# A change to a kernel

A Trainium2 kernel in raw Bass. Each change is traced through the code before it is run; then its result is given, and at the end why.

## The inputs

From the reference program:

~~~python
D_MODEL = 1024
BATCH = 1
SEQ = 256
DEPTH = 2
BLOCK_Q = 128
EPS = 1e-6
NEG = -1e30
D_FF = 2816
MLA_HEADS = 8
MLA_Q_RANK = 256
MLA_KV_RANK = 128
MLA_NOPE = 64
MLA_ROPE = 32
MLA_V = 64
ROPE_THETA = 10000.0
SWA_HEADS = 8
SWA_KV_HEADS = 2
SWA_HD = 64
SWA_WINDOW = 128
NSA_HEADS = 8
NSA_KV_HEADS = 2
NSA_HD = 64
NSA_CMP_LEN = 32
NSA_CMP_STRIDE = 16
NSA_CMP_HIDDEN = 128
NSA_SEL_LEN = 64
NSA_TOPK = 16
NSA_WINDOW = 512
NSA_FORCE = 1e4
DIFF_HEADS = 4
DIFF_HD = 64
N_BUCKETS = 32
MAX_DIST = 128
N_BIAS_HEADS = SWA_HEADS + NSA_HEADS + DIFF_HEADS
N_BRANCH = 4
BRANCH_W = 512
IN_COLS = sum(COL_SIZES)
N_MIXERS = 2
N_ATTN_LAYERS = (DEPTH + 1) // 2
N_RET_LAYERS = DEPTH // 2
NORM_EPS = 1e-6
N_NORMS = 6
DILATED_GROUPS = ((128, 1), (512, 4), (2048, 16))
N_GROUPS = len(DILATED_GROUPS)
H_A = 16
DH_A = 64
D_A = H_A * DH_A
ATTN_IN_COLS = N_GROUPS * 3 * D_A
BLK = 64
NEG_INF = -1e30
NUM_BUCKETS = 32
REL_MAX_DISTANCE = 1024
H_R = 4
DK_R = D_MODEL // H_R
D_V = H_R * DV_R
def setup_inputs(seed=0):
    out = dict(first_inputs(seed))
    for name, value in second_inputs(seed + 1).items():
        if name != "x":
            out[name + "_2"] = value
    return out
def setup_inputs(seed=0):
    import zlib
    import numpy as np
    out = dict(_drawn_inputs(seed))
    spreads = {}
    factors = {'mla_q_norm': 5.474, 'swa_sinks': 3.882}
    for name, (base, spread) in spreads.items():
        noise = np.random.default_rng([zlib.crc32(name.encode()), seed]).standard_normal(out[name].shape)
        drawn = base * np.exp(spread * noise) if base else spread * noise
        out[name] = jnp.asarray(drawn.astype(out[name].dtype))
    for name, factor in factors.items():
        out[name] = (out[name] * factor).astype(out[name].dtype)
    return out
~~~

## The kernel

This version passes the check below. Parts that the changes do not touch are left out, as marked.

~~~python
from contextlib import ExitStack
import math
import numpy as np
import concourse.bass as bass
from concourse import mybir
F32 = mybir.dt.float32
BF16 = mybir.dt.bfloat16
F32R = mybir.dt.float32r
ALU = mybir.AluOpType
ACT = mybir.ActivationFunctionType
AX_X = mybir.AxisListType.X
P = 128
SEQ = 256
TT = SEQ // P
D = 1024
KD = D // P
DEPTH = 2
D_FF = 2816
FT = D_FF // P
EPS = 1e-6
NEG = -1e30
SLOT = 3072
NS = 4
A_COLS = 384
T_PER_SLOT = SLOT // D
MLA_H, NOPE, ROPE, MLA_V = 8, 64, 32, 64
# ... lines 27 to 31 left out
N_BUCKETS, MAX_DIST = 32, 128
# ... lines 33 to 37 left out
T_SQ, T_SK, T_NQ, T_CMP, T_KS, T_KW, T_DQ, T_DK, N_T = 0, 4, 5, 9, 11, 12, 13, 17, 21
# ... lines 39 to 45 left out
C_FFN = FT
C_T = N_T // T_PER_SLOT
C_A = 4
C_WO = 3
T_SLOTS = [4, 5, 7, 8, 10, 12, 13]
S_MLA, S_W1, S_W1_2, S_MERGE_0, S_MERGE_1, S_GATE_0, S_MERGE_3, S_GATE_1, S_BRANCH_2, S_WO = 6, 9, 11, 14, 18, 22, 23, 27, 29, 31
C_MIX = S_WO + C_WO
C_LAYER = 2 * C_FFN + C_MIX
TILE_ORDER = ([T_CMP, T_CMP + 1] + [T_SQ + n for n in range(4)] + [T_SK] + [T_NQ + n for n in range(4)]
              + [T_KS, T_KW] + [T_DQ + n for n in range(4)] + [T_DK + n for n in range(4)])
C_DIL = 3 * 8 + C_WO
C_RET_QK, C_RET_V, C_RET_O = 6, 16, 6
C_RET = C_RET_QK + C_RET_V + C_RET_O
N_SLOTS = DEPTH * C_LAYER + 4 * C_FFN + C_DIL + C_RET
# ... lines 60 to 68 left out
SPLIT_SLOTS = [c for c in range(N_SLOTS) if SLOT_KIND[c] != RAW]
SPLIT_INDEX = {c: k for k, c in enumerate(SPLIT_SLOTS)}
def _bucket_5(dist):
    n = np.maximum(dist, 0)
    half = N_BUCKETS // 2
# ... lines 74 to 76 left out
def _bucket_2(rel):
    half, exact = NB2 // 2, NB2 // 4
# ... lines 79 to 126 left out
def build(nc, stream, x_rows, norm_gT_2, gains_2, table_2, pick_2, ret_const, decay, norm_gT, mla_gT, sinks, posT, lam, subln, table_1, consts, flip_dram, pick_1, out):
    ctx = ExitStack()
    with ctx:
        def sb(name, shape, dt=F32):
            return ctx.enter_context(nc.sbuf_tensor(name, shape, dt))
        def sem(name):
            return ctx.enter_context(nc.semaphore(name))
        ring = sb("ring", [P, NS, SLOT])
        ring_offset = nc.sbuf_base - NS * SLOT * 4
        ring_lo = nc.alloc_sbuf_tensor_at("ring_lo", [P, NS, SLOT], F32R, offset=ring_offset, align_bytes=32)
        ring_hi = sb("ring_hi", [P, 2, SLOT], F32R)
        h = sb("h", [P, TT, D])
        xn = sb("xn", [P, TT, D])
        uT = sb("uT", [P, KD, 2, SEQ], F32R)
        uTh, uTl = uT[:, :, 0, :], uT[:, :, 1, :]
        hid_hi = sb("hid_hi", [P, 2, SEQ], F32R)
        hid_lo = sb("hid_lo", [P, 2, SEQ], F32R)
# ... lines 144 to 151 left out
        norm_g = sb("norm_g", [P, DEPTH, 3, KD])
# ... lines 153 to 159 left out
        h_sq = sb("h_sq", [P, TT])
        r_tok = sb("r_tok", [P, TT])
        y_sq = sb("y_sq", [P, TT, 2])
# ... lines 163 to 169 stand in the diff
        lg = sb("lg", [P, 5, 8])
        stats = sb("stats", [P, 4, 6])
# ... lines 172 to 183 left out
        ident = at["ident"]
# ... lines 185 to 195 left out
        mT_2 = flatY[:, 0:KD * SEQ].rearrange("p (k t) -> p k t", k=KD)
# ... lines 197 to 218 left out
        gain_rows = [gains[:, n, :] for n in range(5)] + [flatY[:, 2048:3072], flatY[:, 3072:4096]]
        flatM = mlaT_all[:, :, :].rearrange("p a b -> p (a b)")
        mT = flatM[:, 0:2048].rearrange("p (k t) -> p k t", k=KD)
# ... lines 222 to 247 left out
        yT_2 = flatM[:, :].rearrange("p (k t) -> p k t", k=16)
# ... lines 249 to 252 left out
        ps = ctx.enter_context(nc.psum_tensor("ps", [P, 8, 512], F32))
        vecs_2 = nc.dram_tensor("bias_vectors_2", (16, NV_2), F32, kind="Internal").ap()
        vecs = nc.dram_tensor("bias_vectors", (21, 512), F32, kind="Internal").ap()
        weights_in = [sem(f"weights_in_{s}") for s in range(NS)]
# ... lines 257 to 267 left out
        dve_chain = sem("dve_chain")
        h_in = sem("h_in")
        part_ready = sem("part_ready")
        h_ready = sem("h_ready")
        final_added = sem("final_added")
# ... lines 273 to 279 stand in the diff
        perm_ready = sem("perm_ready")
        y_squared = sem("y_squared")
        y_mean = sem("y_mean")
        ry_ready = sem("ry_ready")
# ... lines 284 to 296 left out
        hi_ready = sem("hi_ready")
        lo_ready = sem("lo_ready")
# ... lines 299 to 325 left out
        stored_2 = sem("stored_2")
# ... lines 327 to 376 left out
        block = ctx.enter_context(nc.Block())
        H_DMAS = 4
# ... lines 379 to 384 stand in the diff
        MIX_2 = [C_DIL, C_RET]
        HEADS_2 = 16
        NS2 = HEADS_2
        def layer_slot_2(i):
            return C2 + i * (2 * C_FFN + C_DIL)
        PIECES_DIL = 2 * (N_T + TT * C_A + 8 + MLA_H)
        PIECES_RET = PIECES_DIL + 8 * 8
        RET_PIECES = [("qk", t) for t in range(16)]
        for hh in range(RH):
            RET_PIECES += [("row", hh, n) for n in range(8)] + [("turn", hh - 1, n) for n in range(2) if hh]
        RET_PIECES += [("turn", RH - 1, n) for n in range(2)]
        def ret_piece(*what):
# ... lines 397 to 404 stand in the diff
            if n < 6:
                q = qkD[:, b, n, :]
                return (bass.AP(tensor=q.tensor, offset=q.offset + P - 1, ap=[q.ap[0], [P, 2], [-1, P]]),
                        bank[:, 0:SEQ], HD ** -0.5)
            return vD[:, b, n - 6, :], bank[:, 0:A_COLS], n - 6
        def dilated_out(hp):
# ... lines 411 to 417 stand in the diff
            if what[0] == "turn":
                k = 4 * hh + 2 * n
                return yT_2[:, k:k + 2, :].rearrange("p k t -> p (k t)"), bank, None
            a, tt = n // 2, n % 2
            return (None, (hh, a, tt), bank)
# ... lines 423 to 509 left out
        def piece_copied(n):
            mine = sum(ON_ACT[:n + 1])
            return (piece_act_out, mine) if ON_ACT[n] else (piece_dve_out, n + 1 - mine)
# ... lines 513 to 548 left out
        def high(c):
            return ring_hi[:, SPLIT_INDEX[c] % 2, :]
# ... lines 551 to 585 left out
        def done_retention(g, take):
            c0 = layer_slot_2(1) + C_FFN
            end = c0 + C_RET_QK + C_RET_V
            what = RET_PIECES[g - PIECES_RET]
# ... lines 590 to 595 left out
        def _(sp):
# ... lines 597 to 606 left out
            with sp.Fori(1, rounds) as r:
                for s in range(NS):
                    sp.wait_ge(ring_used, r * NS + (s + 1 - NS))
                    load(stream[bass.ds(r * NS + s, 1), :, :].rearrange("o p n -> (o p) n"), s)
            for c in range(rounds * NS, N_SLOTS):
                sp.wait_ge(ring_used, c + 1 - NS)
                load(stream[c, :, :], c % NS)
        @block.tensor
        def _(pe):
            pending = [0]
            def weights(c, i=None):
                v = 16 * (c // NS + 1)
                pe.wait_ge(weights_in[c % NS], v if i is None else 16 * i + v)
            def slot(c):
                return ring[:, c % NS, :]
            def low(c):
                return ring_lo[:, c % NS, :]
            def split_weights(c, i=None):
                v = SPLIT_INDEX[c] + 1
                pe.wait_ge(lo_ready, v if i is None else NS * i + v)
# ... lines 627 to 635 left out
            def mm(out_, lhsT, rhs, start, stop, **kw):
                m = pe.matmul(out_, lhsT, rhs, start=start, stop=stop, **kw)
                if pending[0]:
                    m.then_inc(ring_used, pending[0])
                    pending[0] = 0
                return m
            def norm(p, banks):
                if p == 0:
# ... lines 644 to 650 stand in the diff
                            last = pe.transpose(ps[:, banks[kp], j * SEQ + tt * P:j * SEQ + tt * P + P],
                                                h[:, tt, k * P:(k + 1) * P], ident)
                            if pending[0]:
                                last.then_inc(ring_used, pending[0])
# ... lines 655 to 667 stand in the diff
                            cols, bank = slice(part * D + k * P, part * D + (k + 1) * P), ps[:, 4 + 2 * (t % 2) + part, :]
                            mm(bank, high(c)[:, cols], uT[:, k, :, :].rearrange("p a t -> p (a t)"), k == 0, False,
                               skip_group_check=True)
                            last = mm(bank[:, 0:SEQ], low(c)[:, cols], uTh[:, k, :], False, k == KD - 1,
                                      skip_group_check=True)
                    last.then_inc(gu_ready, 1)
# ... lines 674 to 699 stand in the diff
                        down(c0 + t, t, i)
                gate_up(c0 + FT - 1, FT - 1)
                down(c0 + FT - 2, FT - 2)
                down(c0 + FT - 1, FT - 1, None, True)
            def piece_bank(l, what, n):
                before = piece_before(what, n)
                if before is not None:
                    pe.wait_ge(*piece_copied(piece(l, *before)))
                return ps[:, PIECES[PIECE_INDEX[what, n]][2], :]
            def rows(l, p):
                c0 = mix_slot(l)
                for a in range(C_A):
# ... lines 712 to 715 left out
                    for ks in ((range(5), range(5, KD)) if a < 2 else (range(KD),)):
                        if ks[0] == 5:
                            pe.wait_ge(lo_back, 2 * l + a + 1)
                        for tt in range(TT):
                            for k in ks:
                                if a == 0 and tt == 0:
                                    pe.wait_ge(uT_dve_ready, KD * p + k + 1)
# ... lines 723 to 741 left out
            def tile(l, t):
                c = mix_slot(l) + T_SLOTS[t // T_PER_SLOT]
                split_weights(c)
                bank = piece_bank(l, "tile", t)
# ... lines 746 to 763 left out
            def mla_up(l):
# ... lines 765 to 769 left out
                for n in range(4):
                    bank, tt, half = piece_bank(l, "up", n), n // 2, n % 2
# ... lines 772 to 775 left out
                for n in range(4, 8):
                    bank, tt, half = piece_bank(l, "up", n), (n - 4) // 2, n % 2
# ... lines 778 to 780 left out
            def mla_heads(l, first):
# ... lines 782 to 784 left out
                for n in range(first, first + 4):
                    bank = piece_bank(l, "head", n)
# ... lines 787 to 931 left out
            def merge(l, m):
                b, ct, gate, branch, offset, o = merge_parts(m)
                c, bank = mix_slot(l) + offset, ps[:, 7 - m % 2, :]
                if m < 2:
                    pe.wait_ge(*piece_copied(piece(l, "tile", N_T - 2 + m)))
# ... lines 937 to 946 left out
                if branch:
                    if ct == 0:
                        pe.wait_ge(branch_in, COPIES_LAYER * l + COPIES_OF_BRANCH[b])
                    for k in range(4):
                        last = mm(bank[:, SEQ:2 * SEQ], slot(c)[:, o + k * P:o + (k + 1) * P], yT[b if b < 2 else 3 - b][:, k, :],
                                  k == 0, k == 3)
                last.then_inc(gb_ready, 1)
                if m == N_MERGE - 1 or merge_parts(m + 1)[4] != offset:
                    pending[0] += 1
# ... lines 956 to 985 stand in the diff
                    last = stationary_weights(bank[:, 0:SEQ], c, slice(t * D + k * P, t * D + (k + 1) * P), k,
                                              k == 0, k == KD - 1)
                last.then_inc(piece_ready, 1)
            def row_piece(g, c, tt):
                bank = piece_bank_2(g)
# ... lines 991 to 1002 left out
            def dilated_pieces(c0, hp, ns, p):
                for n in ns:
                    g = PIECES_DIL + 8 * hp + n
                    c = c0 + 3 * hp + (n // 3 if n < 6 else 2)
# ... lines 1007 to 1016 stand in the diff
                        root_row(p, 5)
                    if hp == 0 and n == 3:
                        pe.wait_ge(row_ready, p + 1)
                        for tt in range(TT):
                            last = pe.matmul(ps[:, 4, tt:tt + 1], r_row[0:1, tt * P:(tt + 1) * P], ones[0:1, 0:1],
# ... lines 1022 to 1025 left out
            def dilated_scores(s):
                hp, qt = s // 2, s % 2
                b = hp % 2
                if qt == 0:
                    pe.wait_ge(*piece_copied(PIECES_DIL + 8 * hp + 5))
# ... lines 1031 to 1051 left out
            def dilated_values(s):
                hp, qt = s // 2, s % 2
                b = hp % 2
                if qt == 0:
                    for g in (PIECES_DIL + 8 * hp + 6, PIECES_DIL + 8 * hp + 7):
                        pe.wait_ge(*piece_copied(g))
                    if hp >= 2:
                        pe.wait_ge(stored_2, hp - 1)
# ... lines 1060 to 1066 left out
            def dilated(c0, p):
                dilated_pieces(c0, 0, range(8), p)
                for s in range(NS2 + 1):
# ... lines 1070 to 1073 left out
                    hp = s // 2 + 1
                    if hp < 8:
                        dilated_pieces(c0, hp, range(4 * (s % 2), 4 * (s % 2) + 4), p)
# ... lines 1077 to 1083 stand in the diff
                    for a in range(4):
                        c = c0 + C_RET_QK + 4 * hh + a
                        split_weights(c)
                        for tt in range(TT):
                            row_piece(pc[0], c, tt)
                            pc[0] += 1
                        pending[0] += 1
                def turn(hh):
                    pe.wait_ge(ret_head, hh + 1)
                    for n in range(2):
                        bank = piece_bank_2(pc[0])
# ... lines 1095 to 1100 left out
                        pc[0] += 1
                for t in range(16):
                    c = c0 + t // 3
# ... lines 1104 to 1113 stand in the diff
                    if t % 3 == 2 or t == 15:
                        pending[0] += 1
# ... lines 1116 to 1124 left out
                def inner_values(hh):
                    for n in (6, 7):
                        pe.wait_ge(*piece_copied(ret_piece("row", hh, n)))
                    if hh == RH - 1:
                        for n in range(2):
                            pe.wait_ge(*piece_copied(ret_piece("turn", hh - 1, n)))
                    pe.wait_ge(ret_inner, hh + 1)
                    for d in range(2):
                        for it in range(TT):
                            js = [j for j in range(TT) if (j <= it if d == 0 else j >= it)]
                            for j in js:
                                last = mm(ps[:, ret_banks(hh) + 2 * d + it, :], inner[:, d, j, it * P:(it + 1) * P],
# ... lines 1137 to 1143 stand in the diff
                    if hh:
                        turn(hh - 1)
                    if hh == RH - 1:
                        for n in range(2):
                            pe.wait_ge(*piece_copied(ret_piece("turn", 0, n)))
                        project(range(0, 4))
                    inner_values(hh)
                for n in range(2):
                    pe.wait_ge(*piece_copied(ret_piece("turn", RH - 2, n)))
                project(range(4, 12))
                turn(RH - 1)
                for n in range(2):
                    pe.wait_ge(*piece_copied(ret_piece("turn", RH - 1, n)))
# ... lines 1157 to 1193 left out
        def _(act):
            def take_high(c):
                act.wait_ge(weights_in[c % NS], 16 * (c // NS + 1))
                if SPLIT_INDEX[c] >= 2:
                    act.wait_ge(ring_used, emptied_before(c))
                act.activation(split_part(c, high(c)), split_part(c, ring[:, c % NS, :]), ACT.Copy)\
                    .then_inc(hi_ready, 1)
            def take_high_back(c):
# ... lines 1202 to 1220 stand in the diff
                        return v if i is None else NS * i + v
                    v, c = FT * f + g + 1, c0 + g
                    if i is not None:
# ... lines 1224 to 1226 left out
                    act.activation(high(c)[:, 2 * D:3 * D], ring[:, c % NS, 2 * D:3 * D], ACT.Copy).then_inc(down_hi, 1)
# ... lines 1228 to 1233 left out
                    act.activation(hid_hi[:, g % 2, :], prod[:, g % 2, :], ACT.Copy).then_inc(hid_hi_ready, 1)
                    if c + 2 < N_SLOTS:
                        c += 2
                        w = 16 * (c // NS + 1)
                        act.wait_ge(weights_in[c % NS], w if i is None else 16 * i + w)
                        act.activation(high(c)[:, 0:2 * D], ring[:, c % NS, 0:2 * D], ACT.Copy).then_inc(hi_ready, 1)
# ... lines 1240 to 1246 left out
            def square_outputs(q):
                for n in range(4):
                    act.wait_ge(part_ready, 4 * q + n + 1)
                    act.activation(ps[:, 4 + n, :], ps[:, n, :], ACT.Square, scale=D ** -0.5,
                                   accum_out=y_sq[:, n // 2, n % 2:n % 2 + 1]).then_inc(y_squared, 1)
# ... lines 1252 to 1265 left out
            def dilated(c0):
# ... lines 1267 to 1272 left out
                for s in range(NS2 + 1):
# ... lines 1274 to 1279 left out
                    if s < NS2:
                        for j in range(2):
                            x = small[:, 2 * (s % 2) + j, :]
                            act.wait_ge(max_2_ready, 2 * s + j + 1)
                            act.activation(probs[:, j, :], biased_2[:, j, :], ACT.Exp, bias=x[:, 2:3],
                                           accum_out=x[:, 4:5]).then_inc(exp_2_done, 1)
# ... lines 1286 to 1289 left out
                    hp = s // 2 + 1
# ... lines 1291 to 1378 left out
            def exps(l, t):
# ... lines 1380 to 1382 left out
                for j, u in enumerate(UNITS[2 * t:2 * t + 2]):
# ... lines 1384 to 1387 left out
                    last = act.activation(p[:, P:3 * P], x[:, P:3 * P], ACT.Exp, bias=s[:, 1, j, 1:2],
                                          accum_out=s[:, 2, j, 1:2])
# ... lines 1390 to 1453 left out
            for n in range(4):
                tt, cols = n // 2, slice(512 * (n % 2), 512 * (n % 2) + 512)
                act.wait_ge(final_added, n + 1)
                act.activation(xn[:, tt, cols], h[:, tt, cols], ACT.Square, scale=D ** -0.5,
                               accum_out=y_sq[:, tt, n % 2:n % 2 + 1]).then_inc(y_squared, 1)
            for i in range(DEPTH):
# ... lines 1460 to 1467 left out
                else:
                    act.wait_ge(r_ready, 7 + 3 * i + 1)
# ... lines 1470 to 1477 left out
        def _(dve):
            chain = [0]
            def link(ins):
                chain[0] += 1
                ins.then_inc(dve_chain, 1)
                dve.wait_ge(dve_chain, chain[0])
            def take_low(c):
                dve.wait_ge(hi_ready, SPLIT_INDEX[c] + 1)
                dve.tensor_tensor(split_part(c, ring_lo[:, c % NS, :]), split_part(c, ring[:, c % NS, :]),
                                  split_part(c, high(c).bitcast(F32)), ALU.subtract).then_inc(lo_ready, 1)
            def take_low_back(c):
# ... lines 1489 to 1495 stand in the diff
                    hi = uTh[:, k, :].bitcast(F32)
                    if residues:
                        hi = hi.rearrange("p (r j) -> p j r", r=4)
                    dve.scalar_tensor_tensor(dst, src, gain[:, k:k + 1], hi, ALU.mult,
# ... lines 1500 to 1511 stand in the diff
                dve.wait_ge(row_psum, p + 1)
                src = ps[:, bank, 0:SEQ]
                if residues:
                    dve.tensor_copy(r_row[:, :].rearrange("p (r j) -> p j r", r=4),
                                    src.rearrange("p (j r) -> p j r", r=4)).then_inc(row_ready, 1)
                else:
                    dve.tensor_copy(r_row[:, :], src).then_inc(row_ready, 1)
                dve.wait_ge(row_ready, p + 1)
            def ffn(f, c0, p):
                def tile(g, i=None):
                    def later(v):
                        return v if i is None else NS * i + v
                    v, c = FT * f + g + 1, c0 + g
                    dve.wait_ge(down_hi, later(v))
# ... lines 1526 to 1532 stand in the diff
                    dve.wait_ge(gu_summed, later(v))
                    dve.tensor_tensor(gu[:, g % 2, :, :], gu[:, g % 2, :, :],
                                      r_row[:, :].rearrange("p (a c) -> p a c", a=1).to_broadcast([P, 2, SEQ]),
                                      ALU.mult).then_inc(gu_scaled, 1)
                    dve.wait_ge(silu_ready, later(v))
                    dve.tensor_tensor(prod[:, g % 2, :], sil[:, g % 2, :], gu[:, g % 2, 1, :],
                                      ALU.mult).then_inc(prod_ready, 1)
# ... lines 1540 to 1546 stand in the diff
                                          high(c)[:, 0:2 * D].bitcast(F32), ALU.subtract).then_inc(lo_ready, 1)
                tile(0)
                tile(1)
                with dve.Fori(0, (FT - 6) // NS) as i:
                    for t in range(NS):
                        tile(2 + t, i)
# ... lines 1553 to 1561 stand in the diff
                dve.wait_ge(y_squared, 4 * j + 2 * tt + 2)
                dve.scalar_tensor_tensor(y_sq[:, tt, 0:1], y_sq[:, tt, 0:1], EPS, y_sq[:, tt, 1:2], ALU.add,
                                         ALU.add).then_inc(y_mean, 1)
            def add_normed(q, gain, factor):
# ... lines 1566 to 1580 stand in the diff
                dve.wait_ge(piece_ready, g + 1)
                dst, src, factor = where(g)
                if factor is None:
# ... lines 1584 to 1590 left out
            def dilated(p):
                copy_row(p, 5, True)
                for n in range(8):
                    copy_2(PIECES_DIL + n, dilated_copy)
                    done_dilated(n, take_low)
                    if n == 3:
                        dve.wait_ge(perm_psum, 1)
                        dve.tensor_copy(r_tok[:, :], ps[:, 4, 0:TT]).then_inc(perm_ready, 1)
                later = []
                for s in range(NS2):
                    hp, qt = s // 2, s % 2
# ... lines 1602 to 1718 left out
                copies("turn", RH - 1)
            def final_norm():
# ... lines 1721 to 1731 stand in the diff
                dst, src = place
                dve.wait_ge(piece_ready, piece(l, what, n) + 1)
                dve.tensor_copy(dst, src).then_inc(piece_dve_out, 1)
# ... lines 1735 to 1755 left out
            def lambdas():
# ... lines 1757 to 1761 left out
                for l in range(DEPTH):
                    dve.tensor_reduce(nlam[:, l, 2:4], lam_prod[:, 2 * l:2 * l + 2, :],
                                      AX_X, ALU.add).then_inc(lam_sums, 1)
# ... lines 1765 to 1971 left out
            def attention(l):
# ... lines 1973 to 1977 left out
                def add(i):
# ... lines 1979 to 2005 left out
            def decay_rates():
                dve.wait_ge(decay_exp, 1)
                link(dve.tensor_scalar(lg[:, 2, :], lg[:, 1, :], -1.0, 1.0, ALU.mult, ALU.add))
                dve.tensor_scalar(lg[:, 4, :], lg[:, 2, :], -1.0, 1.0, ALU.mult, ALU.add).then_inc(decay_one_minus, 1)
# ... lines 2010 to 2017 left out
            dve.memset(ones[:, :], 1.0).then_inc(filled, 1)
# ... lines 2019 to 2022 left out
            dve.tensor_copy(vec_sb[0:13, 512:1024], ps[0:13, 2, :]).then_inc(vec_copied, 1)
            for c in range(2):
# ... lines 2025 to 2034 stand in the diff
                    take_low(layer_slot(l + 1) - C_FFN + j)
                add_output(3 * l + 1, 0.5, h_ready)
                if l == DEPTH - 1:
                    dve.memset(flatM[32:33, NV_2:NV_2 + 48], NEG).then_inc(table_2_masked, 1)
                norm(3 * l + 2, norm_g[:, l, 2, :])
                ffn(2 * l + 1, layer_slot(l + 1) - C_FFN, 3 * l + 2)
                add_output(3 * l + 2, 0.5, h_ready if l + 1 < DEPTH else final_added)
# ... lines 2042 to 2051 stand in the diff
                else:
                    retention(10)
                for j in range(2):
# ... lines 2055 to 2060 left out
        def _(pool):
            def inv_root(n_cols, needs, count, signals):
                pool.wait_ge(needs, count)
                pool.tensor_tensor(rsq[:, 0:n_cols], ssq[:, 0:n_cols], half_neg[:, 0:n_cols],
                                   ALU.pow).then_inc(signals, 1)
            def root(p):
                pool.wait_ge(h_mean, p + 1)
                pool.tensor_tensor(r_tok[:, :], h_sq[:, :], half_neg[:, 0:TT], ALU.pow).then_inc(r_ready, 1)
# ... lines 2069 to 2141 left out
                inv_root(4, ret_moments, hh + 1, ret_inv)
            output_roots(5)
            root(11)
            output_roots(6)
            for tt in range(TT):
                pool.wait_ge(h_ready, 4 * 11 + 2 * tt + 2)
                pool.dma_start(out[tt * P:(tt + 1) * P, :], h[:, tt, :]).then_inc(x_stored, 16)
            pool.wait_ge(x_stored, 32)
def lam_init(l):
    return 0.8 - 0.6 * math.exp(-0.3 * l)
def _tiles(w):
    k, n = w.shape
    return w.reshape(k // P, P, n // P, P).transpose(2, 1, 0, 3)
def pack_stream(x):
# ... lines 2156 to 2162 left out
        for part, w in enumerate((wg, wu)):
# ... lines 2164 to 2180 left out
    def row_form(w):
        nonlocal c
        for n in range(0, w.shape[1], A_COLS):
            part = w[:, n:n + A_COLS].reshape(KD, P, -1).transpose(1, 0, 2)
# ... lines 2185 to 2290 left out
~~~

## The check

Each version is built for the chip and then run in the instruction-level simulator with its race detector on. The run must end, and the outputs must be finite and agree with the reference within bounds. A version can fail by a data race, a semaphore race, a deadlock, NaN or inf, wrong values, a read of memory that it has not written, or a refusal by the build. The simulator fills memory that was never written with NaN and refuses most reads of bytes that still belong to an earlier tile.

## Change 1, to the kernel above

~~~diff
--- before.py
+++ after.py
@@ -163,7 +163,6 @@
         r_y = sb("r_y", [P, TT])
         ones = sb("ones", [P, P])
         r_row = sb("r_row", [P, SEQ])
-        diag = sb("diag", [P, TT, P])
         half_neg = sb("half_neg", [P, 8])
         small = sb("small", [P, 4, 14])
         norm_g2 = sb("norm_g2", [P, DEPTH, 3, KD])
@@ -273,7 +272,6 @@
         h_squared = sem("h_squared")
         h_mean = sem("h_mean")
         r_ready = sem("r_ready")
-        diag_ready = sem("diag_ready")
         row_psum = sem("row_psum")
         row_ready = sem("row_ready")
         perm_psum = sem("perm_psum")
@@ -379,6 +377,8 @@
         PARAM_DMAS = 6
         def layer_slot(l):
             return l * C_LAYER
+        def bank_order(q):
+            return (0, 2, 1, 3) if q < 5 else (0, 1, 2, 3)
         def mix_slot(l):
             return l * C_LAYER + C_FFN
         C2 = DEPTH * C_LAYER
@@ -397,8 +397,14 @@
             return PIECES_RET + RET_PIECES.index(what)
         def ret_banks(hh):
             return 1 if hh + 1 < RH else 4
+        def piece_psum_2(g):
+            n = g - (PIECES_DIL if g < PIECES_RET else PIECES_RET)
+            return ps[:, n - 2 if n in (2, 3) else 6 + g % 2, :]
+        def piece_before_2(g):
+            n = g - (PIECES_DIL if g < PIECES_RET else PIECES_RET)
+            return None if n < 4 else g - 4 if n < 6 else g - 2
         def dilated_copy(g):
-            n, bank = (g - PIECES_DIL) % 8, ps[:, 6 + g % 2, :]
+            n, bank = (g - PIECES_DIL) % 8, piece_psum_2(g)
             b = ((g - PIECES_DIL) // 8) % 2
             if n < 6 and n % 2:
                 return qkD[:, b, n, :], bank[:, 0:SEQ], 1.0
@@ -411,7 +417,7 @@
             return (mT_2[:, hp, :].rearrange("p (j r) -> p r j", r=4),
                     ps[:, 4 + hp % 2, 0:SEQ].rearrange("p (r j) -> p r j", r=4))
         def retention_copy(g):
-            what, bank = RET_PIECES[g - PIECES_RET], ps[:, 6 + g % 2, :]
+            what, bank = RET_PIECES[g - PIECES_RET], piece_psum_2(g)
             if what[0] == "qk":
                 return qkT[:, what[1], :], bank[:, 0:SEQ], 1.0
             hh, n = what[1:]
@@ -644,7 +650,7 @@
                     pe.wait_ge(h_in, 16 * H_DMAS)
                 for kp in range(KD // 2):
                     if p:
-                        pe.wait_ge(h_ready, 4 * p - (kp < 2))
+                        pe.wait_ge(h_ready, 4 * p - 2 * (kp < 2))
                     for j in range(2):
                         for tt in range(TT):
                             k = 2 * kp + j
@@ -655,13 +661,17 @@
                                 pending[0] = 0
                     last.then_inc(xT_ready, 1)
             def root_row(p, bank):
-                pe.wait_ge(diag_ready, p + 1)
-                pe.matmul(ps[:, bank, 0:SEQ], ones[:, :], diag[:, :, :].rearrange("p t c -> p (t c)"),
-                          start=True, stop=True).then_inc(row_psum, 1)
+                pe.wait_ge(r_ready, p + 1)
+                for tt in range(TT):
+                    last = pe.matmul(ps[:, bank, tt * P:(tt + 1) * P], r_tok[:, tt:tt + 1].to_broadcast([P, P]), ident,
+                                     start=True, stop=True)
+                last.then_inc(row_psum, 1)
             def ffn(f, c0, p, last_of_all=False):
                 def gate_up(c, t, i=None, first=False):
                     split_weights(c, i)
                     for part in range(2):
+                        if part and t == 1:
+                            pe.wait_ge(row_ready, p + 1)
                         for k in range(KD):
                             if first and part == 0:
                                 pe.wait_ge(uT_dve_ready, KD * p + k + 1)
@@ -674,26 +684,24 @@
                 def down(c, t, i=None, final=False):
                     v = FT * f + (c - c0) + 1
                     pe.wait_ge(hidden_ready, v if i is None else NS * i + v)
-                    for tt in range(TT):
-                        for half in range(2):
-                            cols = slice(2 * D + half * 512, 2 * D + half * 512 + 512)
-                            x_hi, x_lo = (x[:, t % 2, tt * P:(tt + 1) * P] for x in (hid_hi, hid_lo))
-                            for x, w in ((x_hi, high(c)), (x_hi, low(c)), (x_lo, high(c))):
-                                last = pe.matmul(ps[:, tt * 2 + half, :], x, w[:, cols], start=False,
-                                                 stop=final and x is x_lo, skip_group_check=True)
-                            if final:
-                                last.then_inc(part_ready, 1)
+                    for n in bank_order(p) if final else range(4):
+                        tt, half = n // 2, n % 2
+                        cols = slice(2 * D + half * 512, 2 * D + half * 512 + 512)
+                        x_hi, x_lo = (x[:, t % 2, tt * P:(tt + 1) * P] for x in (hid_hi, hid_lo))
+                        for x, w in ((x_hi, high(c)), (x_hi, low(c)), (x_lo, high(c))):
+                            last = pe.matmul(ps[:, n, :], x, w[:, cols], start=False,
+                                             stop=final and x is x_lo, skip_group_check=True)
+                        if final:
+                            last.then_inc(part_ready, 1)
                     if not final:
                         last.then_inc(ring_used, 1)
                     elif not last_of_all:
                         pending[0] += 1
                 gate_up(c0, 0, first=True)
-                root_row(p, 3)
                 for b in range(4):
-                    if b == 3:
-                        pe.wait_ge(row_ready, p + 1)
                     pe.matmul(ps[:, b, :], zero_bf[:, :], zero_bf[:, 0:1].to_broadcast([1, 512]),
                               start=True, stop=False, skip_group_check=True)
+                root_row(p, 7)
                 with pe.Fori(0, FT // NS) as i:
                     for t in range(NS):
                         gate_up(c0 + t + 1, t + 1, i)
@@ -956,30 +964,30 @@
             def finish_merge(l):
                 for m in range(32, N_MERGE):
                     merge(l, m)
-                out_project(mix_slot(l) + S_WO, lambda k, tt: mT[:, k, tt * P:(tt + 1) * P], KD,
+                out_project(mix_slot(l) + S_WO, lambda k, tt: mT[:, k, tt * P:(tt + 1) * P], KD, 3 * l + 1,
                             (merged, 32 * l + branches_before(32) + 1))
-            def out_project(c0, lhs, nk, blocks=None, ks=None):
+            def out_project(c0, lhs, nk, q, blocks=None, ks=None):
                 for k in range(nk) if ks is None else ks:
                     c = c0 + k // 3
                     weights(c)
                     if blocks is not None:
                         pe.wait_ge(blocks[0], blocks[1] + k)
-                    for tt in range(TT):
-                        for half in range(2):
-                            cols = slice((k % 3) * D + half * 512, (k % 3) * D + half * 512 + 512)
-                            if k == nk - 1:
-                                pe.matmul(ps[:, tt * 2 + half, :], lhs(k, tt), slot(c)[:, cols],
-                                          start=False, stop=True).then_inc(part_ready, 1)
-                            else:
-                                mm(ps[:, tt * 2 + half, :], lhs(k, tt), slot(c)[:, cols], k == 0, False)
+                    for n in bank_order(q) if k == nk - 1 else range(4):
+                        tt, half = n // 2, n % 2
+                        cols = slice((k % 3) * D + half * 512, (k % 3) * D + half * 512 + 512)
+                        if k == nk - 1:
+                            pe.matmul(ps[:, n, :], lhs(k, tt), slot(c)[:, cols],
+                                      start=False, stop=True).then_inc(part_ready, 1)
+                        else:
+                            mm(ps[:, n, :], lhs(k, tt), slot(c)[:, cols], k == 0, False)
                     if k % 3 == 2 or k == nk - 1:
                         pending[0] += 1
             def piece_bank_2(g):
-                s, v = piece_copied(g - 2)
-                pe.wait_ge(s, v)
-                return ps[:, 6 + g % 2, :]
-            def tile_piece(g, c, t, needs=None, bank=None):
-                bank = piece_bank_2(g) if bank is None else bank
+                if piece_before_2(g) is not None:
+                    pe.wait_ge(*piece_copied(piece_before_2(g)))
+                return piece_psum_2(g)
+            def tile_piece(g, c, t, needs=None):
+                bank = piece_bank_2(g)
                 for k in range(KD):
                     if needs is not None:
                         pe.wait_ge(uT_dve_ready, needs + k + 1)
@@ -1007,10 +1015,8 @@
                     split_weights(c)
                     if hp == 0 and n in (2, 5):
                         pe.wait_ge(lo_back, 2 * DEPTH + n // 3 + 1)
-                    if hp == 0 and n < 2:
-                        tile_piece(g, c, n, KD * p if n == 0 else None, ps[:, 6 + g % 2, :])
-                    elif n < 6:
-                        tile_piece(g, c, n % 3)
+                    if n < 6:
+                        tile_piece(g, c, n % 3, KD * p if hp == 0 and n == 0 else None)
                     else:
                         row_piece(g, c, n - 6)
                     if hp == 0 and n == 1:
@@ -1077,7 +1083,7 @@
                     if s:
                         dilated_values(s - 1)
                 pe.wait_ge(pT_2_ready, 2 * NS2)
-                out_project(c0 + 24, lambda k, tt: mT_2[:, k, tt * P:(tt + 1) * P], KD, (stored_2, 1))
+                out_project(c0 + 24, lambda k, tt: mT_2[:, k, tt * P:(tt + 1) * P], KD, p, (stored_2, 1))
             def retention(c0, p):
                 pc = [PIECES_RET]
                 def rows_of(hh):
@@ -1104,10 +1110,7 @@
                     split_weights(c)
                     if t in (2, 5):
                         pe.wait_ge(lo_back, 2 * DEPTH + 2 + t // 3 + 1)
-                    if t < 2:
-                        tile_piece(pc[0], c, t, KD * p if t == 0 else None, ps[:, 6 + pc[0] % 2, :])
-                    else:
-                        tile_piece(pc[0], c, t % 3)
+                    tile_piece(pc[0], c, t % 3, KD * p if t == 0 else None)
                     if t == 1:
                         root_row(p, 5)
                     pc[0] += 1
@@ -1137,7 +1140,7 @@
                                           vH[hh % 2][:, j, :], j == js[0], j == js[-1])
                     last.then_inc(ret_y, 1)
                 def project(ks):
-                    out_project(c0 + C_RET_QK + C_RET_V, lambda k, tt: yT_2[:, k, tt * P:(tt + 1) * P], 16, None, ks)
+                    out_project(c0 + C_RET_QK + C_RET_V, lambda k, tt: yT_2[:, k, tt * P:(tt + 1) * P], 16, p, None, ks)
                 for hh in range(RH):
                     inner_scores(hh)
                     rows_of(hh)
@@ -1202,19 +1205,13 @@
                 act.wait_ge(ring_used, emptied_before(c))
                 act.activation(high(c)[:, 2 * D:], ring[:, c % NS, 2 * D:], ACT.Copy).then_inc(hi_back, 1)
             def norm(p, gain, residues=False):
-                def square(tt):
-                    if p:
-                        act.wait_ge(h_ready, 4 * p - 2 + 2 * tt)
-                    act.activation(xn[:, tt, :], h[:, tt, :], ACT.Square,
-                                   accum_out=h_sq[:, tt:tt + 1]).then_inc(h_squared, 1)
                 if p == 0:
                     act.wait_ge(h_in, 16 * H_DMAS)
-                square(0)
                 for k in range(KD):
                     act.wait_ge(xT_ready, 4 * p + k // 2 + 1)
                     dst, src = turned_places(uTh, k, turned_psum(p, k), residues)
                     act.activation(dst, src, ACT.Copy, scale=gain[:, k:k + 1]).then_inc(uT_act_ready, 1)
-                square(1)
+                act.activation(xn[:, 0, :], h[:, 0, :], ACT.Square, accum_out=h_sq[:, 0:1]).then_inc(h_squared, 1)
             def ffn(f, c0):
                 def tile(g, i=None):
                     def later(v):
@@ -1489,7 +1486,11 @@
                 dve.wait_ge(hi_back, BACK_SLOTS.index(c) + 1)
                 dve.tensor_tensor(ring_lo[:, c % NS, 2 * D:], ring[:, c % NS, 2 * D:],
                                   high(c)[:, 2 * D:].bitcast(F32), ALU.subtract).then_inc(lo_back, 1)
-            def norm(p, gain, residues=False, backs=()):
+            def take_low_late(c):
+                dve.wait_ge(hi_ready, SPLIT_INDEX[c] + 1)
+                dve.tensor_tensor(ring_lo[:, c % NS, 0:2 * D], ring[:, c % NS, 0:2 * D],
+                                  high(c)[:, 0:2 * D].bitcast(F32), ALU.subtract).then_inc(lo_ready, 1)
+            def norm(p, gain, residues=False, late=None, backs=()):
                 for k in range(KD):
                     dve.wait_ge(uT_act_ready, KD * p + (k // 2) * 2 + 2)
                     dst, src = turned_places(uTl, k, turned_psum(p, k), residues)
@@ -1500,12 +1501,12 @@
                                              ALU.subtract).then_inc(uT_dve_ready, 1)
                 for c in backs[:1]:
                     take_low_back(c)
-                dve.wait_ge(h_squared, 2 * (p + 1))
+                link(dve.tensor_tensor_reduce(xn[:, 1, :], h[:, 1, :], h[:, 1, :], 1.0, 0.0, ALU.mult, ALU.add,
+                                              accum_out=h_sq[:, 1:2]))
+                dve.wait_ge(h_squared, p + 1)
                 dve.tensor_scalar(h_sq[:, :], h_sq[:, :], 1.0 / D, EPS, ALU.mult, ALU.add).then_inc(h_mean, 1)
-                dve.wait_ge(r_ready, p + 1)
-                for tt in range(TT):
-                    last = dve.tensor_scalar(diag[:, tt, :], ident, r_tok[:, tt:tt + 1], None, ALU.mult)
-                last.then_inc(diag_ready, 1)
+                if late is not None:
+                    take_low_late(late)
                 for c in backs[1:]:
                     take_low_back(c)
             def copy_row(p, bank, residues=False):
@@ -1526,7 +1527,7 @@
                     dve.tensor_tensor(ring_lo[:, c % NS, 2 * D:3 * D], ring[:, c % NS, 2 * D:3 * D],
                                       high(c)[:, 2 * D:3 * D].bitcast(F32), ALU.subtract)
                     if i is None and g == 0:
-                        copy_row(p, 3)
+                        copy_row(p, 7)
                     dve.wait_ge(gu_halved, later(v))
                     dve.tensor_tensor(gu[:, g % 2, :, :], ps[:, 4 + 2 * (g % 2):6 + 2 * (g % 2), 0:SEQ],
                                       gu_low, ALU.add).then_inc(gu_summed, 1)
@@ -1540,7 +1541,7 @@
                     dve.wait_ge(hid_hi_ready, later(v))
                     dve.tensor_tensor(hid_lo[:, g % 2, :], prod[:, g % 2, :], hid_hi[:, g % 2, :].bitcast(F32),
                                       ALU.subtract).then_inc(hidden_ready, 1)
-                    if c + 2 < N_SLOTS:
+                    if g < FT - 1 and c + 2 < N_SLOTS:
                         c += 2
                         dve.wait_ge(hi_ready, later(SPLIT_INDEX[c] + 1))
                         dve.tensor_tensor(ring_lo[:, c % NS, 0:2 * D], ring[:, c % NS, 0:2 * D],
@@ -1553,9 +1554,9 @@
                 for g in range(FT - 4, FT):
                     tile(g)
             def add_output(q, factor, signals):
-                for n in range(4):
+                for i, n in enumerate(bank_order(q)):
                     tt, cols = n // 2, slice(512 * (n % 2), 512 * (n % 2) + 512)
-                    dve.wait_ge(part_ready, 4 * q + n + 1)
+                    dve.wait_ge(part_ready, 4 * q + i + 1)
                     dve.scalar_tensor_tensor(h[:, tt, cols], ps[:, n, :], factor, h[:, tt, cols],
                                              ALU.mult, ALU.add).then_inc(signals, 1)
             def mean_of_output(j, tt):
@@ -1566,15 +1567,16 @@
                 j = q - 5
                 for n in range(4):
                     tt, cols = n // 2, slice(512 * (n % 2), 512 * (n % 2) + 512)
-                    dve.wait_ge(y_squared, 4 * j + n + 1)
-                    dve.scalar_tensor_tensor(xn[:, tt, cols], ps[:, n, :], factor, gain[:, cols], ALU.mult, ALU.mult)
                     if n % 2:
                         mean_of_output(j, tt)
-                for tt in range(TT):
+                    else:
+                        dve.wait_ge(y_squared, 4 * j + n + 1)
+                    dve.scalar_tensor_tensor(xn[:, tt, cols], ps[:, n, :], factor, gain[:, cols], ALU.mult, ALU.mult)
+                for n in (0, 2, 1, 3) if q < 11 else (0, 1, 2, 3):
+                    tt, cols = n // 2, slice(512 * (n % 2), 512 * (n % 2) + 512)
                     dve.wait_ge(ry_ready, 2 * j + tt + 1)
-                    for cols in (slice(0, 512), slice(512, 1024)):
-                        dve.scalar_tensor_tensor(h[:, tt, cols], xn[:, tt, cols], r_y[:, tt:tt + 1], h[:, tt, cols],
-                                                 ALU.mult, ALU.add).then_inc(h_ready, 1)
+                    dve.scalar_tensor_tensor(h[:, tt, cols], xn[:, tt, cols], r_y[:, tt:tt + 1], h[:, tt, cols],
+                                             ALU.mult, ALU.add).then_inc(h_ready, 1)
             def copy_2(g, where):
                 if ON_ACT[g]:
                     return
@@ -1721,11 +1723,11 @@
                 for tt in range(TT):
                     mean_of_output(0, tt)
                 dve.wait_ge(gains_in, 16 * 8)
-                for tt in range(TT):
+                for n in (0, 2, 1, 3):
+                    tt, cols = n // 2, slice(512 * (n % 2), 512 * (n % 2) + 512)
                     dve.wait_ge(ry_ready, tt + 1)
-                    for cols in (slice(0, 512), slice(512, 1024)):
-                        dve.scalar_tensor_tensor(h[:, tt, cols], h[:, tt, cols], r_y[:, tt:tt + 1],
-                                                 gain_rows[0][:, cols], ALU.mult, ALU.mult).then_inc(h_ready, 1)
+                    dve.scalar_tensor_tensor(h[:, tt, cols], h[:, tt, cols], r_y[:, tt:tt + 1],
+                                             gain_rows[0][:, cols], ALU.mult, ALU.mult).then_inc(h_ready, 1)
                 dve.wait_ge(vec_2_ready, 1)
                 dve.tensor_copy(vec_2_sb, ps[:, 1, :]).then_inc(vec_2_copied, 1)
             def copy_piece(l, what, n, place):
@@ -2025,10 +2027,10 @@
                 take_low(c)
             for l in range(DEPTH):
                 c = layer_slot(l) + C_FFN
-                norm(3 * l, norm_g[:, l, 0, :])
+                norm(3 * l, norm_g[:, l, 0, :], late=layer_slot(l) + 1 if l else None)
                 ffn(2 * l, layer_slot(l), 3 * l)
                 add_output(3 * l, 0.5, h_ready)
-                norm(3 * l + 1, norm_g[:, l, 1, :], backs=(c, c + 1))
+                norm(3 * l + 1, norm_g[:, l, 1, :], late=c + 1, backs=(c, c + 1))
                 projections(l)
                 attention(l)
                 for j in range(2):
@@ -2042,10 +2044,10 @@
             final_norm()
             for i in range(DEPTH):
                 c = layer_slot_2(i) + C_FFN
-                norm(6 + 3 * i, norm_g2[:, i, 0, :])
+                norm(6 + 3 * i, norm_g2[:, i, 0, :], late=layer_slot_2(i) + 1)
                 ffn(4 + 2 * i, layer_slot_2(i), 6 + 3 * i)
                 add_normed(6 + 3 * i, gain_rows[1 + 3 * i], 0.5)
-                norm(7 + 3 * i, norm_g2[:, i, 1, :], i == 0, (c, c + 1))
+                norm(7 + 3 * i, norm_g2[:, i, 1, :], i == 0, c + 1, (c, c + 1))
                 if i == 0:
                     dilated(7)
                     decay_rates()
~~~

### Trace

1. The hunks, in order.
 - `diag` and `diag_ready` go.
 - `bank_order(q)` is new: (0,2,1,3) below q=5, otherwise natural.
 - `piece_psum_2` and `piece_before_2` move pieces 2 and 3 of dilated and retention to banks 0 and 1.
 - The PE transposes wait for `4 * p - 2` on `h_ready` when `kp < 2`.
 - `root_row` multiplies broadcast `r_tok` by `ident`. The ffn row moves from bank 3 to bank 7.
 - `down` and `out_project` finish in `bank_order`.
 - `norm` squares h[:,0] on ACT and h[:,1] on DVE, both into `xn`.
 - `take_low_late` replaces the last c+2 split of `ffn`.
 - `add_output`, `add_normed` and `final_norm` change their order. `add_normed` also issues the mean before the odd product.

2. Row arithmetic. The output is sum over k of `r_tok[k]` * `ident[k,n]`, which is `r_tok[n]` on every partition, the same as ones times diag. Each matmul writes 128 fp32 columns of one bank. The second `start=True` clears written bits and not data, so the first half survives. `r_tok` comes from Pool's `root`, which increments `r_ready`, and PE waits for `p + 1`. The overwrite by `root(p+1)` needs a later `h_mean`; in ffn and dilated DVE first passes `copy_row`, which waits for `row_psum`. Ordered there; the row copy of the mixer `rows` is left out.

3. Bank 7 in ffn. Could the row hit transposed data still being read? `gate_up(c0, 0, first=True)` waits for all eight `uT_dve_ready` steps before `root_row(p, 7)`. `gate_up` t=1 uses banks 6 and 7, and its part 1 waits for `row_ready` p+1. DVE produces that in `tile(0)`, before its `gu_halved` wait. PE has already issued tile 0, so there is no cycle. At t=5 and later the banks are reused under the normal flow.

4. Counts of `lo_ready`. With FT=22, g=20 prepares the next c0 and g=21 now prepares nothing. The missing c0+1 comes from `late`: norm 3 uses `layer_slot(1)+1`, norms 1 and 4 use `c + 1`, norms 6 and 9 use `layer_slot_2(i)+1`, and norms 7 and 10 use `c + 1`. Norm 0 relies on the initial `take_low`, and norm 2 on the `take_low` of two slots before it. ACT still supplies `hi_ready` at g=21. One increment is removed and one added, in the same slot order. The late split waits on nothing from the PE work it enables, so no deadlock appears.

5. Output order for q<5. The PE order 0,2,1,3 matches DVE's `enumerate(bank_order(q))`, so the i-th `part_ready` belongs to the bank read. Two `h_ready` increments cover columns 0:512 of both token tiles, which are k=0..3 and so kp<2. Norm 6 sees 20 + 2 = 22 = 4*6-2 from `final_norm`. For q=5 the order is natural, matching `final_added` on ACT. For q≥6 the order is natural, matching `square_outputs`. At q=11 `h_ready` grows naturally, matching Pool's `4 * 11 + 2 * tt + 2`. The transpose banks passed to PE `norm` are left out, so whether kp<2 can touch bank 1 is not decided here.

6. Pieces. PIECES_DIL is 2*(21+8+8+8)=90 and PIECES_RET is 154, both even. Pieces 0 and 1 use banks 6 and 7; 2 and 3 use banks 0 and 1; 4 waits for 0, 5 for 1, 6 for 4 and 7 for 5. Every reuse of 6 or 7 waits for that bank's last piece. Banks 0 and 1 held ffn output, read before the `h_ready` that started the norm. Piece 0 waits for all `uT_dve_ready`, which covers transposes there as well. The copies use the same function. Later users of banks 0 and 1 sit in left-out lines.

7. The new squares. ACT waits for `xT_ready` 4p+4, and PE issued the later transposes only after `h_ready` 4p, so h[:,0] is complete. DVE's read of h[:,1] follows `uT_act_ready`, itself behind that chain. At p=0 the chain starts at `h_in`. The reduction's `h_sq[:,1:2]` is followed by a `link` wait, then by `h_squared` p+1, before `tensor_scalar` reads both columns. Both inputs are one SBUF tensor starting in the same quadrant. This part closes.

8. `add_normed`, q=6, j=1. The DVE program is now:
 - wait `y_squared` 5, write xn part 0;
 - `mean_of_output(1,0)`, write xn part 1;
 - wait `y_squared` 7, write xn part 2;
 - `mean_of_output(1,1)`, write xn part 3;
 - wait `ry_ready` 3, update h from xn part 0;
 - wait `ry_ready` 4, update from parts 2, 1 and 3.
 What tells DVE that the write of xn part 3 finished? The write `dve.scalar_tensor_tensor(xn[:, tt, cols], ps[:, n, :], ...)` has no increment. `ry_ready` 4 descends from `y_mean`, incremented by the mean issued before that write. It can cover parts 0, 1 and 2, and never part 3.

9. Can another wait cover it? The `h_ready` increments of the updates are not waited on by DVE before part 3 is read. `y_squared` comes from ACT and does not follow the xn write. Before the change the product came first and the mean second, so `ry_ready` 2j+2 proved all four parts complete. That edge is gone for part 3. `norm` waits on a later chain, too late for this read.

10. q=11, j=6, natural order. Part 1 is written after `mean_of_output(6,0)`. The update for n=1 waits for `ry_ready` 13, which stems from that mean only, so part 1 is unproven as well. Part 3 is again unproven after `ry_ready` 14.

11. Is queue order enough? The VectorE page of the Trainium skill says the pipeline DRAIN does not make a same-engine read-after-write safe, and that a semaphore is needed by the vendor compiler's rule. It also measured that one intervening DVE op removed the stale read. Here three h updates stand between, so silicon would probably give right values. A detector that accepts only semaphore order sees a write and a read of xn[:,1,512:1024] with nothing between them. The printed code follows that stricter habit: `link`, the self-wait on `row_ready` and the self-wait on `gu_summed` all guard DVE reading its own output.

12. The remaining change in `final_norm` only permutes disjoint h columns. Its waits `ry_ready` 1, 2, then 1 and 2 again are monotonic and already met. No fault there.

13. Weighing. Counts, row values, bank 7 and the split schedule close. The unordered DVE pair on `xn` is present on every schedule from q=6, and twice at q=11. Values would most likely stay right, so the expected first failure is the race report on xn. The uncertainty is whether the detector accepts DVE program order with ops between. A secondary doubt is the unseen transpose banks against DVE's read of bank 1, also a race.

Verdict before the run: it fails with a data race (chance of passing: 36 in 100).

### Result

The version failed with a data race.

~~~text
RaceCondition: Single-core race (core 0)
READ(xn) without proper synchronization with prior op WRITE(xn) which is DVE instruction #1859, but this READ is only synchronized with DVE instructions through #1858.
Prior Instruction I-16737 : DVE TensorScalarPtr out=[dt.float32@xn_set+1536:[[2048, 128], [1, 512]]] in=[dt.float32@ps_set+1536:[[4096, 128], [1, 512]], 0.5, dt.float32@bias_set+1536:[[5376, 128], [1, 512]]] op0=AluOpType.mult reverse0=False op1=AluOpType.mult reverse1=False apply_transpose=False is_tensor_scalar_addr=False is_scalar_tensor_tensor=True is_tensor_tensor_scan=False negate_second_output=False 
Current Instruction I-16745 : DVE TensorScalarPtr wait:S[ry_ready]>=4 out=[dt.float32@h_set+1536:[[2048, 128], [1, 512]]] in=[dt.float32@xn_set+1536:[[2048, 128], [1, 512]], dt.float32@r_y_set+1:[[2, 128], [1, 1]], dt.float32@h_set+1536:[[2048, 128], [1, 512]]] op0=AluOpType.mult reverse0=False op1=AluOpType.add reverse1=False apply_transpose=False is_tensor_scalar_addr=False is_scalar_tensor_tensor=True is_tensor_tensor_scan=False negate_second_output=False  update:S[h_ready]++1
~~~

## Trying a fix

Steps 8 to 10 found it. The write of DVE instruction #1859 at `xn_set+1536` is part 3's product, and the read waiting for `ry_ready` >= 4 is covered through #1858, the early mean. Odd products need their own completion wait; linking them keeps the means early.

~~~diff
--- before.py
+++ after.py
@@ -1572,5 +1572,7 @@
                     else:
                         dve.wait_ge(y_squared, 4 * j + n + 1)
-                    dve.scalar_tensor_tensor(xn[:, tt, cols], ps[:, n, :], factor, gain[:, cols], ALU.mult, ALU.mult)
+                    product = dve.scalar_tensor_tensor(xn[:, tt, cols], ps[:, n, :], factor, gain[:, cols], ALU.mult, ALU.mult)
+                    if n % 2:
+                        link(product)
                 for n in (0, 2, 1, 3) if q < 11 else (0, 1, 2, 3):
                     tt, cols = n // 2, slice(512 * (n % 2), 512 * (n % 2) + 512)
~~~

Each odd product now increments `dve_chain` and DVE waits for that count, so parts 1 and 3 are complete before any update reads them, at q=11 too. Even products stay covered by the following mean. The chain counter is static and `add_normed` stands outside the printed device loops. The wait needs nothing from another engine. The remaining risk is a fault hidden in the later pieces, whose users of banks 0 and 1 are partly left out. Chance of passing: 83 in 100.

The patched version passed the check.

The run confirms that linking the odd products closes the reported race and that nothing behind it fails; the patched version was not run on a chip. The patch cures the fault and keeps the early means. "Odd products need their own completion wait" is too wide: in the order (0, 2, 1, 3), part 1 is read after `ry_ready` 2j+2, which covers it. There the link only adds order and holds DVE until the product ends.

## Why change 1 failed

The deciding rule is the message's: a DVE read of DVE-written bytes needs synchronization, and the signal of a compute op proves, through its descendants too, the write of that op and the writes of the compute ops issued before it on its engine, but by itself no write issued after it there. In the original kernel the product preceded the mean, so `ry_ready` covered it.

On a chip three `h` updates stand between write and read. The VectorE page of the Trainium skill measured that one intervening DVE op removes the stale read, so likely only the checker objects (not run).

The trace in hindsight. The trace's forecast was right, and steps 8 and 9 decided it. Step 3 is false where it says "At t=5 and later the banks are reused": `4 + 2 * (t % 2) + part` gives bank 7 again at t=3. The verdict did not need it. Step 12 is false where it calls the waits on `ry_ready` monotonic: 1, 2, 1, 2 is not, and only the count is, so the last two waits are already met. Step 10's second fault, part 1 at q=11 after `ry_ready` 13, is real in the code though not reported. The patched version closes it with the link on part 1. The detector doubt of steps 11 and 13 is settled: intervening ops do not satisfy it. The doubt of steps 5 and 13 about transpose banks rested on left-out lines. The patched version keeps `bank_order` and the `kp < 2` wait, and it passed in the simulator.

To carry over. When an op that signals is moved ahead of a write on the same engine, recheck every later read that used the signal's descendants as proof that the write had finished, in each order the reads can take.
